# A change to a kernel

A Trainium2 kernel in raw Bass. Each change is traced through the code before it is run; then its result is given, and at the end why.

## The inputs

From the reference program:

~~~python
D_MODEL = 1024
BATCH = 1
SEQ = 512
DEPTH = 1
HEAD_DIM = 64
A_HEADS = 4
A_VDIM = 2 * HEAD_DIM
B_HEADS = 8
B_KV_HEADS = 2
B_WINDOW = 128
C_HEADS = 8
C_KV_HEADS = 2
CMP_BLOCK = 32
CMP_STRIDE = 16
CMP_HIDDEN = 256
SEL_BLOCK = 64
N_SELECT = 16
C_WINDOW = 512
MIX_WIDTH = B_HEADS * HEAD_DIM
N_BRANCH = 3
D_FF = 4 * D_MODEL
NUM_BUCKETS = 32
MAX_DISTANCE = 128
TOTAL_HEADS = A_HEADS + B_HEADS + C_HEADS
Q_BLOCK = 128
SEL_Q_BLOCK = 64
NEG_INF = -1e30
FORCE_BONUS = 1e4
EPS = 1e-6
SPLIT_SIZES = (
    A_HEADS * 2 * HEAD_DIM,
    A_HEADS * 2 * HEAD_DIM,
    A_HEADS * A_VDIM,
    B_HEADS * HEAD_DIM,
    B_KV_HEADS * HEAD_DIM,
    B_KV_HEADS * HEAD_DIM,
    C_HEADS * HEAD_DIM,
    6 * C_KV_HEADS * HEAD_DIM,
    C_HEADS * 3,
    N_BRANCH * D_MODEL,
)
IN_COLS = sum(SPLIT_SIZES)
DEPTH_2 = 2
CHUNK = 64
LEFT_CHUNKS = 8
BAND = (LEFT_CHUNKS + 1) * CHUNK
N_HEADS_A = 8
N_HEADS_C = 8
WIDTH_A = N_HEADS_A * HEAD_DIM
WIDTH_C = N_HEADS_C * HEAD_DIM
N_MOD = 9
def setup_inputs(seed=0):
    out = dict(first_inputs(seed))
    for name, value in second_inputs(seed + 1).items():
        if name != "x":
            out[name + "_2"] = value
    return out
def setup_inputs(seed=0):
    import zlib
    import numpy as np
    out = dict(_drawn_inputs(seed))
    spreads = {}
    factors = {'diff_lambda': 8.0,
     'sinks': 8.0,
     'b_ada_2': 3.755,
     'norm_gain_2': 4.495,
     'qk_gain_2': 8.0,
     'rel_bias_2': 8.0,
     'pool_scale_2': 8.0}
    for name, (base, spread) in spreads.items():
        noise = np.random.default_rng([zlib.crc32(name.encode()), seed]).standard_normal(out[name].shape)
        drawn = base * np.exp(spread * noise) if base else spread * noise
        out[name] = __import__('jax').numpy.asarray(drawn.astype(out[name].dtype))
    for name, factor in factors.items():
        out[name] = (out[name] * factor).astype(out[name].dtype)
    return out
~~~

## The kernel

This version passes the check below. Parts that the changes do not touch are left out, as marked.

~~~python
import numpy as np
import concourse.bass as bass
from concourse import mybir
from contextlib import ExitStack
from dataclasses import dataclass
F32 = mybir.dt.float32
F32R = mybir.dt.float32r
ACT = mybir.ActivationFunctionType
ALU = mybir.AluOpType
P = 128
S = 512
D = 1024
KC = D // P
TB = S // P
EPS = 1e-6
HALF = 64
CMP_N = 31
CMP_STRIDE = 16
NEG = -1e30
LAM_INIT = 0.2
V_BC = 408
SLOT = KC * P
NR = 8
NH = 6
GATES = 24
ADA = 3
MODS = 72
FFN_PARTS = (8, 8, 6)
TILES = dict(att_a=1, att_b=2, att_c=2, att_a2=2, att_c2=2)
S_SLOTS = 3
ARENA_KB = 104.25
AHEAD = 3
SM = dict(mix=0, mlp=8, gain=16, subln=24, sinks=25, pos=33, w2=65)
SM_N = 65 + 2 * 2 * HALF
LY = dict(gain=0, b_ada=24, pool=96, pool_scale=608, qk=612, f_bias=616)
LY_N = 617
CS = dict(ident=0, pair_ones=128, tri=256, window=384, chunk=512, cmask=640, valid=764, inv_count=765)
CS_N = 765 + 64
ROOTS = dict(model=(1 / D, EPS), query=(1.0, HALF * EPS), key=(1 / HALF, EPS),
             differential=(1 / (P * (1 - LAM_INIT) ** 2), EPS / (1 - LAM_INIT) ** 2))
SCORE_BANKS, T_BANK, O_BANK, SUM_BANK = (0, 1), 2, 3, 4
MIX_RING = (5, 6, 7)
UP_RING, DOWN_RING, C_BANKS = (2, 3, 0, 1), (4, 5), (6, 7)
ORDER = []
TOTAL = {}
PIECES = []
SPLITS = []
HELD = {}
READY = {}
LATER = []
RING_AT = {}
NORMS = [0]
A_FREE = [0]
ADA_AT = [0]
PLAIN_AT = dict(r1=[], f=[])
def put(*step):
    ORDER.append(step)
def tick(name, n=1):
    TOTAL[name] = TOTAL.get(name, 0) + n
    return TOTAL[name]
def take(bank):
    return HELD.get(bank)
@dataclass(eq=False)
class Piece:
    key: tuple
    cols: int
    split: int
def new_piece(key, cols, split=True):
    PIECES.append(Piece(key, cols, len(SPLITS) if split else -1))
    if split:
        SPLITS.append(len(PIECES) - 1)
    return len(PIECES) - 1
@dataclass(eq=False)
class Group:
    kind: str
    n: int
    src: str
    ring: tuple
    width: int
    pieces: object
    after: object
    block: int = -1
    ends_piece: bool = True
    bank: int = -1
    before: tuple = None
    done: tuple = None
    index: int = 0
    def place(self, c):
        per = self.n // len(self.pieces)
        return self.pieces[c // per], c % per
def mm(g, c, end):
    if c == 0:
        at = RING_AT.get(g.ring, 0)
        g.bank = g.ring[at % len(g.ring)]
        RING_AT[g.ring] = at + 1
        g.before = take(g.bank)
        HELD[g.bank] = None
        g.pieces = g.pieces()
    put("mm", g, c, end, [READY.get((g.src, i)) for i in range(c, end)])
    if end == g.n:
        if g.ends_piece:
            g.done = ("w_used", tick("w_used", len(g.pieces)))
        else:
            g.done = ("block_done", tick("block_done"))
        g.after(g)
def dense(kind, key, after, n=KC, src="h", ring=MIX_RING, width=P):
    return Group(kind, n, src, ring, width, lambda: [new_piece(key, n * width)], after)
def late(step, quanta=1):
    LATER.append([quanta, step])
def passed():
    for e in LATER:
        e[0] -= 1
    if LATER and LATER[0][0] <= 0:
        LATER.pop(0)[1]()
def flush():
    while LATER:
        passed()
def stretches(jobs):
    for job in jobs:
        if isinstance(job, Group):
            for c in range(0, job.n, 2):
                mm(job, c, min(c + 2, job.n))
                passed()
                yield min(2, job.n - c)
        else:
            job()
def run_all(jobs):
    for _ in stretches(jobs):
        pass
def weave(beats, jobs):
    total = sum(job.n for job in jobs if isinstance(job, Group))
    q, done = stretches(jobs), 0
    for k, beat in enumerate(beats):
        beat()
        while done < total * (k + 1) / len(beats):
            done += next(q, total)
    for _ in q:
        pass
    flush()
@dataclass(eq=False)
class Root:
    what: str
    gain: tuple
    dest: tuple
    src: object
    n: int = 0
    sum_before: tuple = None
    out: int = 0
def new_root(what, gain, dest, src):
    q = Root(what, gain, dest, src, tick("qk_squared"))
    for name in ("qk_summed", "qk_rooted", "qk_inverse", "qk_out"):
        assert tick(name) == q.n
    put("qsq", q)
    def rest():
        q.sum_before = take(SUM_BANK)
        HELD[SUM_BANK] = ("qk_rooted", q.n)
        put("qsum", q)
        put("qroot", q)
        if what == "differential":
            tick("br_hi")
            q.out = tick("br_lo")
            HELD[SUM_BANK] = READY[("br_a", dest[1])] = ("br_lo", q.out)
    late(rest)
    return q
def normed(key, what, gain, dest):
    def after(g):
        q = new_root(what, gain, dest, g)
        READY[dest] = q.n
        HELD[g.bank] = ("qk_out", q.n)
    return dense("normed", key, after)
def plain_out(g, dest):
    g.index = tick("plain_out")
    HELD[g.bank] = ("plain_out", g.index)
    READY[dest[0] if g.kind == "token" else dest] = g.index
    if dest[0] in PLAIN_AT:
        PLAIN_AT[dest[0]].append(g.index)
    put("plain", g, dest)
def plain(key, dest, width=P):
    return dense("plain", key, lambda g: plain_out(g, dest), width=width)
def token_groups(key, cols, tensor):
    held = []
    def pieces():
        if not held:
            held.extend(new_piece(key + (k,), 2 * cols) for k in range(4))
        return held
    return [Group("token", KC, "h", MIX_RING, cols, pieces, lambda g: plain_out(g, (tensor, g.block)), b, b == TB - 1)
            for b in range(TB)]
@dataclass(eq=False)
class Norm:
    which: tuple
    sq: tuple
    sum: int
    spread: int
    nt: tuple
    n: int
    squares: dict
    scales: dict
    sum_before: tuple = None
    spread_before: tuple = None
    used: int = 0
def new_norm(which, sq, total, spread, nt):
    NORMS[0] += 1
    return Norm(which, sq, total, spread, nt, NORMS[0], {}, {})
FFN_NORM = ((2, 3), 0, 1, (4, 5))
MIX_NORM = ((0, 1), 2, 3, (0, 1))
def norm_square(m, c):
    b = m.sq[c % 2]
    n = tick("n_squared")
    assert tick("n_added") == n
    m.squares[c] = (n, take(b), READY[("x", c)])
    HELD[b] = ("n_added", n)
    put("nsq", m, c)
def norm_rest(m, firsts):
    for name in ("n_summed", "n_rooted", "n_inverse", "n_spread"):
        assert tick(name) == m.n
    m.sum_before, HELD[m.sum] = take(m.sum), ("n_rooted", m.n)
    m.spread_before = take(m.spread)
    m.used = TOTAL.get("w_used", 0)
    put("nroot", m)
    def scale(c):
        b = m.nt[c % 2]
        n = tick("n_scaled")
        assert tick("h_hi") == n and tick("h_lo") == n
        m.scales[c] = (n, take(b))
        HELD[b] = READY[("h", c)] = ("h_lo", n)
        put("nscale", m, c)
    scale(0)
    scale(1)
    put("nlow", m, 0)
    for c in range(KC):
        if c + 2 < KC:
            scale(c + 2)
            if c + 2 == KC - 1:
                HELD[m.spread] = ("n_scaled", m.scales[KC - 1][0])
        if c + 1 < KC:
            put("nlow", m, c + 1)
        for g in firsts:
            mm(g, c, c + 1)
@dataclass(eq=False)
class Bias:
    n: int
    kind: str
    layer: int
    pair: int
    freed: int = 0
    loaded: int = 0
    masked: int = 0
@dataclass(eq=False)
class Unit:
    kind: str
    layer: int
    pair: int
    half: int
    i: int
    br: str
    lo: int
    blocks: int
    start: bool
    stop: bool
    first: bool
    last: bool
    bias: Bias
    n: int = 0
    bank: int = 0
    s_before: tuple = None
    t_before: tuple = None
    o_before: tuple = None
    need: int = 0
    need_v: int = 0
STAGES = [("att_a", 0), ("att_b", 0), ("att_c", 0), ("att_a2", 0), ("att_c2", 0), ("att_a2", 1), ("att_c2", 1)]
BIASES = [Bias(4 * n + p, k, l, p) for n, (k, l) in enumerate(STAGES) for p in range(4)]
Q_AT = dict(att_a="r0", att_b="r1", att_c="r2", att_a2="r0", att_c2="r2")
V_AT = dict(att_a="v0", att_b="v_bc", att_c="v_bc", att_a2="v0", att_c2="v1")
OUT_AT = dict(att_b="br_b", att_c="br_c", att_a2="br_a", att_c2="br_c")
MASKS = dict(att_a=((3 * P, "tri"),), att_b=((2 * P, "window"), (3 * P, "tri")), att_c=((3 * P, "tri"),),
             att_a2=((3 * P, "chunk"),), att_c2=())
def units_of(kind, layer):
    def of(half, i):
        if kind == "att_c":
            return [(half, i, "win", 0, i + 1), (half, i, "sel", 0, i + 1), (half, i, "cmp", 0, 0)]
        lo = max(0, i - 1) if kind == "att_b" else 0
        return [(half, i, "one", lo, i + 1 - lo)]
    small_first, large_first = (0, 3, 1, 2), (3, 0, 2, 1)
    one = [u for i in small_first for u in of(0, i)]
    if kind == "att_a":
        order = [u for i in small_first for half in (0, 1) for u in of(half, i)]
    else:
        order = [u for two in zip(one, [u for i in large_first for u in of(1, i)]) for u in two]
    out = []
    for pair in range(4):
        units = order[::-1] if pair % 2 else order
        same = [(u[1], kind != "att_a" and u[0]) for u in units]
        bias = BIASES[4 * STAGES.index((kind, layer)) + pair]
        out += [Unit(kind, layer, pair, *u, same.index(w) == j, w not in same[j + 1:], j == 0, j == len(units) - 1,
                     bias) for j, (u, w) in enumerate(zip(units, same))]
    return out
def load_bias(n, freed):
    if n < len(BIASES):
        BIASES[n].freed = freed
        BIASES[n].loaded = tick(f"bias_loaded{n % 2}", 16 * TILES[BIASES[n].kind])
        put("bias", BIASES[n])
def mask_bias(n):
    if n < len(BIASES) and MASKS[BIASES[n].kind]:
        BIASES[n].masked = tick("bias_masked")
        put("mask", BIASES[n])
def keys_of(u):
    if u.kind == "att_b":
        return ("k5", 0)
    if u.kind == "att_c":
        return ("k5", 1 if u.br == "sel" else 2)
    return (Q_AT[u.kind], 4 + u.pair)
def attend(kind, layer):
    units = units_of(kind, layer)
    n = len(units)
    masks = []
    def begin(j):
        if 0 <= j - 1 < n:
            put("prob", units[j - 1])
        if 0 <= j < n:
            u = units[j]
            u.n = tick("scores")
            for name in ("row_max", "exps", "probs", "transposed", "pt_copied", "pv"):
                assert tick(name) == u.n
            u.bank = SCORE_BANKS[u.n % 2]
            u.s_before = take(u.bank)
            HELD[u.bank] = ("row_max", u.n)
            u.need = max(READY[(Q_AT[kind], u.pair)], READY[keys_of(u)])
            put("score", u)
            if u.last:
                load_bias(u.bias.n + 2, u.n)
                masks.append([3, u.bias.n + 2])
        for e in list(masks):
            e[0] -= 1
            if e[0] == 0:
                masks.remove(e)
                mask_bias(e[1])
    def turn(j):
        if 0 <= j < n:
            units[j].t_before = take(T_BANK)
            HELD[T_BANK] = ("pt_copied", units[j].n)
            put("turn", units[j])
# ... lines 342 to 359 left out
def compress():
    hidden = []
    for kv in (0, 1):
        for hid in (0, 1):
            def after(g, kv=kv, hid=hid):
                g.index = tick("cmp_gelu")
                HELD[g.bank] = ("cmp_gelu", g.index)
                put("cgelu", g, kv, hid)
            def pieces(kv=kv, hid=hid):
                return [new_piece(("cmp", kv, hid, m), KC * P, split=False) for m in (0, 1)]
            hidden.append(Group("cmph", CMP_STRIDE, f"cmp_x{kv}", MIX_RING, P, pieces, after))
    def gather(kv):
        for j in range(CMP_STRIDE):
            READY[(f"cmp_x{kv}", j)] = ("cmp_gathered", kv + 1)
        tick("cmp_gathered")
        put("cgather", kv, TOTAL["w_used"])
    def out(kv):
        g = Group("cmpo", 1, "", MIX_RING, P, None, None)
        at = RING_AT[MIX_RING]
        RING_AT[MIX_RING] = at + 1
        g.bank = MIX_RING[at % len(MIX_RING)]
        g.before = take(g.bank)
        tick("cmp_out")
# ... lines 383 to 390 left out
        def rest():
            g.done = take(SUM_BANK)
            HELD[SUM_BANK] = ("cmp_inv", 1)
            for name in ("cmp_sq", "cmp_sum", "cmp_inv", "cmp_root", "kc_done"):
                tick(name)
            put("ckey", g)
# ... lines 397 to 401 left out
        def gated(g):
            g.index = tick("gate_sig")
            HELD[g.bank] = ("gate_sig", g.index)
            put("sig", g)
        def summed(g, d=d):
            g.index = tick("y_read")
            HELD[g.bank] = ("y_read", g.index)
            if mode == "last":
                n = tick("m_hi")
                assert tick("m_lo") == n
                HELD[g.bank] = READY[("m", d)] = ("m_lo", n)
            put("ymul", g, d, mode)
# ... lines 414 to 416 left out
    def product(g):
        n = tick("product")
        assert tick("act_hi") == n and tick("act_lo") == n
        HELD[g.bank] = READY[("a", slot)] = ("act_lo", n)
        put("prod", g, n, slot, A_FREE[0])
    def gated(g):
        g.index = tick("gated")
        HELD[g.bank] = ("gated", g.index)
        put("gate", g, ffn)
        if not ffn:
            product(g)
# ... lines 428 to 430 left out
def down_groups(keys, n, src, res, norm=None):
    out = []
    for d in range(KC):
        def after(g, d=d):
            g.index = tick("x_added")
            HELD[g.bank] = READY[("x", d)] = ("x_added", g.index)
            put("xadd", g, d, res)
            if src == "a":
                A_FREE[0] = g.done[1]
            if norm:
                norm_square(norm, d)
        out.append(dense("down", keys[d], after, n=n, src=src, ring=DOWN_RING))
    return out
def ada_load():
    m = ADA_AT[0]
    ADA_AT[0] += 1
    tick(f"ada_loaded{m % 2}", 16)
    put("adaload", m)
def ada_sum(m, stop):
    assert tick("ada_used") == m + 1
    HELD[C_BANKS[0]] = HELD[C_BANKS[1]] = ("ada_used", m + 1)
    put("adasum", m)
    if ADA_AT[0] < stop:
        ada_load()
def with_ada(jobs, loads, stop, coefs):
    def step(m):
        ada_sum(m, stop)
        if m + 1 == stop:
            for one in coefs:
                put("coef", *one)
    out = list(jobs)
    for i, m in reversed(list(enumerate(loads))):
        out.insert((i + 1) * len(jobs) // (len(loads) + 1), lambda m=m: step(m))
    return out
def cond():
    for b in C_BANKS:
        put("cwait", take(b))
    tick("cond_done")
    put("cond")
def mlp(m):
    for part in range(4):
# ... lines 472 to 479 left out
        nxt = new_norm((0, 0), *FFN_NORM) if last else None
        jobs = groups + down_groups([("md", part, d) for d in range(KC)], KC, "a", "one", nxt)
        run_all(with_ada(jobs, range(4 * part, 4 * part + 4), 16, ((0, 0), (1, 0))))
    flush()
    return nxt
def ffn(l, n, m, nxt):
    at = 0
    ada = 16 * (l + 1) if n == 0 else None
    for part, chunks in enumerate(FFN_PARTS):
# ... lines 489 to 491 left out
        if part == 0:
            norm_rest(m, groups[:3])
            groups = groups[3:]
            if ada is not None:
# ... lines 496 to 498 left out
                ada_load()
        jobs = groups + down_groups([("fd", l, n, part, d) for d in range(KC)], chunks, "a", (l, 2 * n),
                                    nxt if part == 2 else None)
        if ada is not None:
            loads = (range(0, 6), range(6, 12), range(12, 16))[part]
            jobs = with_ada(jobs, [ada + i for i in loads], ada + 16, ((l, 1), (l, 2)))
        run_all(jobs)
        at += chunks
    flush()
def pool_steps(g):
    def shift(step):
        put("pshift", g, step)
    def last():
        tick("pool_in")
        put("plast", g)
    def product():
        at = RING_AT[MIX_RING]
        RING_AT[MIX_RING] = at + 1
        b = MIX_RING[at % len(MIX_RING)]
        n = tick("pool_mm")
        hi, lo = tick("br_hi"), tick("br_lo")
        put("pool", g, b, take(b), n, hi, lo)
        HELD[b] = READY[("br_b", g)] = ("br_lo", lo)
    return [lambda s=s: shift(s) for s in range(g + 1)] + [last], product
def forget():
    tick("forget_dve", 3)
    tick("forget_act", 2)
    tick("cum_stored", 16)
    put("forget")
def layer(l, m):
# ... lines 529 to 533 left out
    norm_rest(mix, order[:2])
    run_all(order[2:] + token_groups((l, "va"), S, "v0"))
    flush()
    u = [plain((l, "u", g), ("r1", g)) for g in range(4)]
    f = plain((l, "f"), ("f",), width=8)
    q = [normed((l, "qc", i), "query", (l, 2), ("r2", i)) for i in range(4)]
    k = [normed((l, "kc", i), "key", (l, 3), ("r2", 4 + i)) for i in range(4)]
    steps = [pool_steps(g) for g in range(4)]
    jobs = [f, u[0], forget, u[1], *steps[0][0], u[2], steps[0][1], *steps[1][0], u[3], steps[1][1]]
    chain = [s for ss, prod in steps[2:] for s in ss + [prod]]
    rest = [q[0], k[0], q[1], k[1], q[2], k[2], q[3], k[3]] + token_groups((l, "vc"), S, "v1")
    for i, g in enumerate(rest):
        jobs.append(g)
        jobs += chain[2 * i:2 * i + 2] if i < 11 else chain[2 * i:]
    weave(attend("att_a2", l), jobs)
    weave(attend("att_c2", l), merge((l + 1, 1), "br_b", "set") + merge((l + 1, 0), "br_a", "mid"))
    if l == 0:
        tick("cond_loaded", 16)
        put("condload")
    run_all(merge((l + 1, 2), "br_c", "last"))
    flush()
    nxt = new_norm((l, 2), *FFN_NORM)
    run_all(down_groups([("wo", l + 1, d) for d in range(KC)], KC, "m", (l, 1), nxt))
    flush()
    after = new_norm((1, 0), *FFN_NORM) if l == 0 else None
    ffn(l, 1, nxt, after)
    return after
def plan():
# ... lines 562 to 576 left out
    mask_bias(1)
    run_all(order[2:] + token_groups(("av",), S, "v0"))
    flush()
    b = [normed(("bq", i), "query", ("small", "gain", 2), ("r1", i)) for i in range(4)]
    ks = [normed(("bk",), "key", ("small", "gain", 3), ("k5", 0)),
# ... lines 582 to 593 left out
    put("condload")
    run_all(merge((0, 2), "br_c", "last"))
    flush()
    m = new_norm(("mlp",), *FFN_NORM)
    run_all(down_groups([("wo", 0, d) for d in range(KC)], KC, "m", "half", m))
    flush()
    m = mlp(m)
    for l in range(2):
        m = layer(l, m)
plan()
for name in ("w_hi", "w_lo"):
    TOTAL[name] = len(SPLITS)
SEMS = sorted(TOTAL)
AT = []
for p in PIECES:
    AT.append((AT[-1] if AT else 0) + p.cols * P)
def pool_order():
    split, used = 0, 0
    def ready():
        nonlocal split
        while split < len(SPLITS) and SPLITS[split] < used + NR and (split < NH or SPLITS[split - NH] < used):
            yield "split", split
            split += 1
    yield from ready()
    for step in ORDER:
        if step[0] == "mask":
            yield step
        if step[0] == "mm" and step[3] == step[1].n and step[1].ends_piece:
            used += len(step[1].pieces)
            yield from ready()
class Engine:
    def __init__(self, eng, sem, chain):
        self.e, self.sem, self.chain, self.n, self.seen = eng, sem, chain, 0, {}
    def wait_ge(self, name, n):
        if n > self.seen.get(name, 0):
            self.e.wait_ge(self.sem[name], n)
            self.seen[name] = n
    def wait_at(self, at):
        if at:
            self.wait_ge(*at)
    def settle(self):
        self.n += 1
        self.e.wait_ge(self.sem[self.chain], self.n)
def build(nc, x_in, weights, ada, first_small, layer_small, biases, lam_in, c_in, consts, out):
    ctx = ExitStack()
    with ctx:
        def sb(name, shape, dt=F32):
            return ctx.enter_context(nc.sbuf_tensor(name, shape, dt))
# ... lines 642 to 670 left out
        tri_16 = sb("tri_16", [P, P], mybir.dt.bfloat16)
        eps_t = sb("eps_t", [P, len(ROOTS)])
        arena = sb("arena", [P, int(ARENA_KB * 256)])
        first_byte = nc.sbuf_base - int(ARENA_KB * 1024)
        def at(name, kb, shape, dt=F32):
            assert kb * 1024 + int(np.prod(shape[1:])) * 4 <= ARENA_KB * 1024, name
            return nc.alloc_sbuf_tensor_at(name, shape, dt, offset=first_byte + int(kb * 1024))
# ... lines 678 to 708 left out
        psum = ctx.enter_context(nc.psum_tensor("psum", [P, 8 * S], F32))
        def root_of(what):
            n = list(ROOTS).index(what)
            return dict(scale=ROOTS[what][0], bias=eps_t[:, n:n + 1])
        def bank(b, n=S):
            return psum[:, b * S:b * S + n]
        def col(t, c, n=1):
            return t[:, c:c + n]
        def norm_coefs(which):
            if len(which) == 1:
                return col(small, SM[which[0]], KC), zeros
            l, n = which
            return norm_a[:, l, n, :], mod[:, l, 3 * n * KC:3 * n * KC + KC]
        def gain_of(gain):
            if gain[0] == "small":
                return col(small, SM[gain[1]] + gain[2])
            return lay[:, gain[0], LY["qk"] + gain[1]:LY["qk"] + gain[1] + 1]
        def res_of(which, d):
            if which == "half":
                return plain_res[:, 0:1]
            if which == "one":
                return plain_res[:, 1:2]
            l, n = which
            return res[:, l, n, d:d + 1]
# ... lines 733 to 735 left out
        cum_dram = nc.dram_tensor("cum_dram", (8, S), F32).ap()
# ... lines 737 to 739 left out
        sem = {n: ctx.enter_context(nc.semaphore(n)) for n in names}
        block = ctx.enter_context(nc.Block())
        @block.sync
        def _(sp):
            E = Engine(sp, sem, "out_done")
# ... lines 745 to 756 left out
        def _(pool):
            E = Engine(pool, sem, "pool_chain")
# ... lines 759 to 770 left out
            def split(h):
                p = SPLITS[h]
                n = PIECES[p].cols
                piece, high = raw[:, p % NR, 0:n], w_hi[:, h % NH, 0:n]
                if h >= NH:
                    E.wait_ge("w_used", SPLITS[h - NH] + 1)
                E.wait_ge(f"loaded{p % NR}", 16 * (p // NR + 1))
                nc.gpsimd.tensor_tensor(high, piece, ones[:, 0:1].to_broadcast([P, n]), ALU.mult)\
                    .then_inc(sem["w_hi"], 1)
                E.wait_ge("w_hi", h + 1)
                nc.gpsimd.tensor_tensor(w_lo[:, p % NR, 0:n], piece, high.bitcast(F32), ALU.subtract)\
                    .then_inc(sem["w_lo"], 1)
            def mask(b):
# ... lines 784 to 786 left out
                for t in range(TILES[b.kind]):
                    for m, (at_col, name) in enumerate(MASKS[b.kind]):
                        tile = bias_t[:, slot, t, at_col:at_col + P]
                        ins = nc.gpsimd.tensor_tensor(tile, tile, cst[:, CS[name]:CS[name] + P], ALU.add)
                        if t == TILES[b.kind] - 1 and m == len(MASKS[b.kind]) - 1:
                            ins.then_inc(sem["bias_masked"], 1)
                        else:
# ... lines 794 to 801 left out
        def _(pe):
            E = Engine(pe, sem, None)
            mm = nc.tensor.matmul
            def mm3(dst, lh, ll, rh, rl, first, last):
                mm(dst, lh, rh, start=first, stop=False)
                mm(dst, lh, rl, start=False, stop=False)
                return mm(dst, ll, rh, start=False, stop=last)
            def products(g, c0, end, needs):
                for c in range(c0, end):
# ... lines 811 to 821 left out
                    else:
# ... lines 823 to 828 left out
                        else:
                            ins = mm3(psum[0:g.width, g.bank * S:(g.bank + 1) * S], wh, wl, hi[:, c, :], lo[:, c, :],
                                      first, last)
                    if g.ends_piece and t == g.n // len(g.pieces) - 1:
                        ins.then_inc(sem["w_used"], 1)
                    elif last:
                        ins.then_inc(sem["block_done"], 1)
            def norm_spread(m):
                E.wait_ge("n_added", m.squares[KC - 1][0])
                E.wait_at(m.sum_before)
                for b in range(TB):
                    ins = mm(psum[:, m.sum * S + b:m.sum * S + b + 1], n_sum[:, b * P:(b + 1) * P], ones[:, 0:1],
                             start=True, stop=True)
                ins.then_inc(sem["n_summed"], 1)
# ... lines 843 to 848 left out
            def root_sum(q):
                E.wait_ge("qk_squared", q.n)
                E.wait_at(q.sum_before)
                lhs = ones[:] if q.what == "differential" else pair_ones
                mm(bank(SUM_BANK), lhs, sq_t[:, q.n % 2, :], start=True, stop=True).then_inc(sem["qk_summed"], 1)
# ... lines 854 to 871 left out
            def turn(u):
                E.wait_ge("probs", u.n)
                E.wait_at(u.t_before)
                t_bank, s = bank(T_BANK), s_sb[:, u.n % S_SLOTS, :]
                if u.br == "cmp":
                    nc.tensor.transpose(t_bank[0:CMP_N, 0:P], s[:, 0:CMP_N], ident).then_inc(sem["transposed"], 1)
                    return
                for b in range(u.blocks):
                    ins = nc.tensor.transpose(t_bank[:, b * P:(b + 1) * P], s[:, b * P:(b + 1) * P], ident)
                ins.then_inc(sem["transposed"], 1)
# ... lines 882 to 920 left out
            for step in ORDER:
# ... lines 922 to 939 left out
                elif what == "ckey":
                    E.wait_ge("cmp_sq", 1)
                    E.wait_at(step[1].done)
                    mm(bank(SUM_BANK, CMP_N), pair_ones, cmp_s[:, 0, :], start=True, stop=True)\
                        .then_inc(sem["cmp_sum"], 1)
# ... lines 945 to 951 left out
        def _(act):
            E = Engine(act, sem, "act_chain")
            fn = nc.scalar.activation
            def norm(m):
                E.wait_ge("n_summed", m.n)
                fn(n_root[:], psum[:, m.sum * S:m.sum * S + TB], ACT.Sqrt, **root_of("model"))\
                    .then_inc(sem["n_rooted"], 1)
            def norm_high(m, c):
                n, _ = m.scales[c]
                E.wait_ge("n_scaled", n)
                E.wait_ge("w_used", m.used)
                fn(h_hi[:, c, :], bank(m.nt[c % 2]), ACT.Identity, bias=norm_coefs(m.which)[1][:, c:c + 1])\
                    .then_inc(sem["h_hi"], 1)
            def root_square(q):
                if q.n > 2:
                    E.wait_ge("qk_summed", q.n - 2)
                if q.what == "differential":
                    E.wait_ge("pv", q.src.n)
                    src = bank(O_BANK)
                else:
                    E.wait_at(q.src.done)
                    src = bank(q.src.bank)
                fn(sq_t[:, q.n % 2, :], src, ACT.Square).then_inc(sem["qk_squared"], 1)
                if q.what == "differential":
                    fn(region["r0"][:, q.dest[1], :], src, ACT.Copy).then_inc(sem["oa_copied"], 1)
            def root(q):
                E.wait_ge("qk_summed", q.n)
                if q.n > 2:
                    E.wait_ge("qk_out", q.n - 2)
                fn(rs_t[:, q.n % 2, :], bank(SUM_BANK), ACT.Sqrt, **root_of(q.what)).then_inc(sem["qk_rooted"], 1)
                if q.what == "differential":
                    E.wait_ge("qk_out", q.n)
                    fn(branch["br_a"][:, q.dest[1], :], bank(SUM_BANK), ACT.Copy).then_inc(sem["br_hi"], 1)
            def plain(g, dest):
                E.wait_at(g.done)
                if dest[0] == "f":
                    fn(f_t[:, 0, :], psum[0:8, g.bank * S:(g.bank + 1) * S], ACT.Copy).then_inc(sem["plain_out"], 1)
                elif dest[0] in values:
                    fn(values[dest[0]][:, dest[1], :], bank(g.bank, g.width), ACT.Copy).then_inc(sem["plain_out"], 1)
                else:
                    fn(region[dest[0]][:, dest[1], :], bank(g.bank), ACT.Copy).then_inc(sem["plain_out"], 1)
            def exps(u):
                w = CMP_N if u.br == "cmp" else u.blocks * P + (u.kind == "att_b")
                s = s_sb[:, u.n % S_SLOTS, 0:w]
                r = u.n % 4
                E.wait_ge("row_max", u.n)
                fn(s, s, ACT.Exp, bias=neg_max[:, r:r + 1], accum_out=row_sum[:, r:r + 1]).then_inc(sem["exps"], 1)
            def turned(u):
                E.wait_ge("transposed", u.n)
                if u.n > 2:
                    E.wait_ge("pv", u.n - 2)
                rows, w = (CMP_N, P) if u.br == "cmp" else (P, u.blocks * P)
                fn(pt_sb[0:rows, u.n % 2, 0:w], psum[0:rows, T_BANK * S:T_BANK * S + w], ACT.Copy)\
                    .then_inc(sem["pt_copied"], 1)
            def bias(b):
                if b.freed:
                    E.wait_ge("row_max", b.freed)
                if b.kind == "att_c2":
                    E.wait_ge("cum_stored", 16 * (b.layer + 1))
                for t in range(TILES[b.kind]):
                    if b.kind == "att_c2":
                        src = cum_dram[2 * b.pair + t:2 * b.pair + t + 1, :].to_broadcast([P, S])
                    else:
                        tile0 = dict(att_a=0, att_b=4, att_c=12, att_a2=20)[b.kind] + 8 * b.layer
                        src = biases[tile0 + TILES[b.kind] * b.pair + t, :, :]
                    act.dma_start(bias_t[:, b.n % 2, t, :], src).then_inc(sem[f"bias_loaded{b.n % 2}"], 16)
            def forget():
                n = 3 * forgets[0]
                E.wait_ge("forget_dve", n + 1)
                fn(f_t[:, 1, :], f_t[:, 0, :], ACT.Abs).then_inc(sem["act_chain"], 1)
                E.settle()
                fn(f_t[:, 1, :], f_t[:, 1, :], ACT.Exp, scale=-1.0).then_inc(sem["act_chain"], 1)
                E.settle()
                fn(f_t[:, 1, :], f_t[:, 1, :], ACT.Ln, bias=1.0).then_inc(sem["forget_act"], 2)
                E.wait_ge("forget_dve", n + 3)
                act.dma_start(cum_dram, f_t[:, 2, :]).then_inc(sem["cum_stored"], 16)
                forgets[0] += 1
            forgets, conds = [0], [0]
            for step in ORDER:
# ... lines 1031 to 1069 left out
                elif what == "cgelu":
                    _, g, kv, hid = step
                    E.wait_at(g.done)
                    if kv:
                        E.wait_ge("cmp_out", 1)
# ... lines 1075 to 1085 left out
                elif what == "sig":
                    g = step[1]
                    if g.index > 2:
                        E.wait_ge("y_read", g.index - 2)
                    E.wait_at(g.done)
                    fn(sig_t[:, g.index % 2, :], bank(g.bank), ACT.Tanh, scale=0.5).then_inc(sem["gate_sig"], 1)
                elif what == "ymul" and step[3] == "last":
# ... lines 1093 to 1095 left out
                elif what == "gate":
                    g, gated = step[1:]
                    if g.index > 2:
                        E.wait_ge("product", g.index - 2)
                    E.wait_at(g.done)
                    fn(g_sb[:, g.index % 2, :], bank(g.bank), ACT.Silu if gated else ACT.Relu)\
                        .then_inc(sem["gated"], 1)
# ... lines 1103 to 1129 left out
        def _(dve):
            E = Engine(dve, sem, "dve_chain")
            v = nc.vector
            def norm_scale(m, c):
                n, before = m.scales[c]
                E.wait_at(before)
                v.scalar_tensor_tensor(bank(m.nt[c % 2]), x[:, c, :], norm_coefs(m.which)[0][:, c:c + 1],
                                       bank(m.spread), ALU.mult, ALU.mult).then_inc(sem["n_scaled"], 1)
            def norm_low(m, c):
                n, _ = m.scales[c]
                E.wait_ge("h_hi", n)
                v.scalar_tensor_tensor(h_lo[:, c, :], bank(m.nt[c % 2]), norm_coefs(m.which)[1][:, c:c + 1],
                                       h_hi[:, c, :].bitcast(F32), ALU.add, ALU.subtract).then_inc(sem["h_lo"], 1)
# ... lines 1143 to 1231 left out
            def cmp_key(g):
                E.wait_ge("cmp_sum", 1)
                v.tensor_scalar(cmp_s[:, 1, :], bank(SUM_BANK, CMP_N), 1.0 / HALF, EPS, ALU.mult, ALU.add)\
                    .then_inc(sem["dve_chain"], 1)
                E.settle()
                v.reciprocal(cmp_s[:, 1, :], cmp_s[:, 1, :]).then_inc(sem["cmp_inv"], 1)
                E.wait_ge("cmp_root", 1)
                v.scalar_tensor_tensor(kc_sb[:], bank(g.bank, CMP_N), col(small, SM["gain"] + 5), cmp_s[:, 0, :],
                                       ALU.mult, ALU.mult).then_inc(sem["kc_done"], 1)
            def merge(g, d, mode):
                sig, y, m = sig_t[:, g.index % 2, :], bank(g.bank), merged[:, d, :]
                E.wait_ge("gate_sig", g.index)
                E.wait_at(g.done)
                if mode == "set":
                    v.scalar_tensor_tensor(m, sig, 1.0, y, ALU.add, ALU.mult).then_inc(sem["y_read"], 1)
# ... lines 1247 to 1256 left out
            def ada_sum(m):
                E.wait_ge("cond_done", 2 if m >= 32 else 1)
                E.wait_ge(f"ada_loaded{m % 2}", 16 * (m // 2 + 1))
                l, c = (m // 8, ADA * (m % 8)) if m < 16 else ((m - 16) // 16, 3 * KC + ADA * (m % 16))
                for t in range(ADA):
                    part = ada_t[:, m % 2, t, :]
                    ins = v.tensor_tensor_reduce(out=part, in0=part, in1=c_bcast, scale=1.0, scalar=0.0, op0=ALU.mult,
                                                 op1=ALU.add, accum_out=mod_raw[:, l, c + t:c + t + 1])
                ins.then_inc(sem["ada_used"], 1)
# ... lines 1266 to 1279 left out
            def pool_shift(g, step):
                n = 4 * pools[0] + g
                src = region["r1"][:, g, :] if step == 0 else pool_s[:, (step - 1) % 2, :]
                dst, sh = pool_s[:, step % 2, :], 2 ** step
                E.wait_ge("plain_out", PLAIN_AT["r1"][n])
                v.tensor_copy(dst[:, 0:sh], src[:, 0:sh]).then_inc(sem["dve_chain"], 1)
                E.settle()
                v.tensor_tensor(dst[:, sh:S], src[:, sh:S], src[:, 0:S - sh], ALU.add).then_inc(sem["dve_chain"], 1)
                E.settle()
# ... lines 1289 to 1318 left out
            for step in ORDER:
# ... lines 1320 to 1379 left out
                elif what == "prod":
                    _, g, n, slot, _ = step
                    E.wait_ge("gated", n)
                    E.wait_at(g.done)
                    v.tensor_tensor(bank(g.bank), g_sb[:, n % 2, :], bank(g.bank), ALU.mult)\
                        .then_inc(sem["product"], 1)
# ... lines 1386 to 1388 left out
                elif what == "xadd":
                    _, g, d, which = step
                    E.wait_at(g.done)
                    v.scalar_tensor_tensor(x[:, d, :], bank(g.bank), res_of(which, d), x[:, d, :], ALU.mult, ALU.add)\
                        .then_inc(sem["x_added"], 1)
# ... lines 1394 to 1410 left out
def tiles_of(w):
    k, n = w.shape
    return w.reshape(k // P, P, n).transpose(1, 0, 2).reshape(P, -1)
def bucket(dist):
    n = np.maximum(dist, 0)
    large = 16 + (np.log(np.maximum(n, 1).astype(np.float32) / np.float32(16)) / np.float32(np.log(8.0))
                  * np.float32(16)).astype(np.int32)
    return np.where(n < 16, n, np.minimum(large, 31))
def kernel(x, w_in, qk_gain, diff_lambda, diff_subln, sinks, cmp_pos, cmp_w1, cmp_w2, w_branch, w_out,
# ... lines 1420 to 1455 left out
    def mix(tag, w_gate, w_branch, w_out):
        for d in range(KC):
            c = slice(d * P, (d + 1) * P)
            blocks["wo", tag, d] = tiles_of(w_out[:, c])
            for n in range(3):
                blocks["g", tag, n, d] = tiles_of(w_gate[:, n * D + d * P:n * D + (d + 1) * P])
                blocks["y", tag, n, d] = tiles_of(w_branch[n][:, c])
# ... lines 1463 to 1469 left out
    for l in range(2):
# ... lines 1471 to 1478 left out
        for n in (0, 1):
            for i in range(sum(FFN_PARTS)):
                c = slice(P * i, P * (i + 1))
                blocks["fg", l, n, i] = tiles_of(ffn_w_gate_2[l, n][:, c])
# ... lines 1483 to 1490 left out
    def cols(v):
        return v.reshape(-1, P).T
    def both(v):
        return np.concatenate([v.T, v.T], axis=0)
# ... lines 1495 to 1525 left out
    aps = {k: nc.dram_tensor(k + "_dram", v.shape, F32, kind="ExternalInput").ap() for k, v in ins.items()}
    out = nc.dram_tensor("out_dram", (P, KC, S), F32, kind="ExternalOutput").ap()
# ... lines 1528 to 1532 left out
~~~

## The check

Each version is built for the chip and then run in the instruction-level simulator with its race detector on. The run must end, and the outputs must be finite and agree with the reference within bounds. A version can fail by a data race, a semaphore race, a deadlock, NaN or inf, wrong values, a read of memory that it has not written, or a refusal by the build. The simulator fills memory that was never written with NaN and refuses most reads of bytes that still belong to an earlier tile.

## Change 1, to the kernel above

~~~diff
--- before.py
+++ after.py
@@ -128,14 +128,12 @@
     for _ in stretches(jobs):
         pass
 def weave(beats, jobs):
-    total = sum(job.n for job in jobs if isinstance(job, Group))
-    q, done = stretches(jobs), 0
     for k, beat in enumerate(beats):
         beat()
-        while done < total * (k + 1) / len(beats):
-            done += next(q, total)
-    for _ in q:
-        pass
+        if k % 6 == 5:
+            passed()
+    flush()
+    run_all(jobs)
     flush()
 @dataclass(eq=False)
 class Root:
~~~

### Trace

1. The diff has one hunk, in `weave`. It drops `total`, the generator `q` and the inner `while done < ...` loop that spread job stretches between beats. All beats now run first, with `passed()` on every sixth, then `flush()`, then `run_all(jobs)`, then the old `flush()`. No buffer, bank or shape changes. What changes is the order of entries in `ORDER`, which the tensor, activation and vector engines walk, together with the `HELD`, `READY` and `LATER` bookkeeping made in that order.

2. First question: do deferred steps in `LATER` still run in time? `new_root` puts `qsq` and defers `rest`, which puts `qsum` and `qroot`. `root_square` waits `qk_summed` at `q.n - 2`. An attention pair in `att_a` has 4 blocks times 2 halves, 8 units, and the root's destination index is per pair, so about one root appears per 24 beats. `passed()` at k = 5, 11, 17, 23, 29 drops a quantum of 1 to 0 and pops that step. The place where `attend` creates the root is among the left-out lines, so the exact beat is unseen; a pop every 6 beats against a root every 24 leaves at most one pending. The new `flush()` drains the rest before any job. Nothing is found here.

3. Next, do jobs suffer from being moved behind all beats? Inside `run_all`, `stretches` still calls `passed()` after every two chunks, so `normed` roots are released as before. Bank waits come from `take(bank)` at the time of the put, and `MIX_RING` (5, 6, 7) is disjoint from banks 0 to 4 used by attention, apart from `SUM_BANK`, whose holder is recomputed at each `rest`. The job side looks consistent.

4. Do beats use something that a job of the same weave produces? `score` needs `READY[(Q_AT[kind], u.pair)]` and the keys. For `att_a2` these lie in `r0`; the visible jobs of that weave write `r1`, `f`, `r2` and `v1`. Lines 529 to 533, which make the `r0` groups, are left out, but `order[2:]` is run before the weave, so no lookup is shown to fail.

5. Bias loads are the other thing beats put. At `if u.last:` the call is `load_bias(u.bias.n + 2, u.n)`. `BIASES` numbers a stage `4 * n + p`: `att_a2` of layer 0 is stage 3, numbers 12 to 15, and `att_c2` of layer 0 is 16 to 19. Pair 0 of `att_a2` requests 14 and pair 1 requests 15, both from the `biases` tensor. Pair 2 is number 14 and requests 16, an `att_c2` bias, while the `att_a2` beats are still running. Pair 3 requests 17.

6. What does number 16 wait for? On the activation queue, `bias(b)` has `if b.kind == "att_c2": E.wait_ge("cum_stored", 16 * (b.layer + 1))`, here 16. The DMA then reads `cum_dram`.

7. Who raises `cum_stored`? The printed increment is `act.dma_start(cum_dram, f_t[:, 2, :]).then_inc(sem["cum_stored"], 16)`, inside the activation engine's own `forget`. `put("forget")` is the third entry of `jobs` in `weave(attend("att_a2", l), jobs)`: `[f, u[0], forget, u[1], ...]`. Before the change, two groups of 8 chunks sufficed to reach it in the early beats, ahead of pair 2's last unit near beat 70. Now `run_all(jobs)` places it after every beat.

8. So the activation stream holds `bias` 16 (wait `cum_stored` >= 16), then the remaining beats, then `forget` (the DMA that adds 16). The semaphore stands at 0, since `tick("cum_stored", 16)` happens once per layer and this is layer 0. The engine's instruction stream is consumed in order, and the wait sits ahead of the only printed producer on that same stream. Could another engine free it? The vector engine's share of `forget` raises `forget_dve`; it cannot start the store.

9. The stall spreads. Activation never issues the `exps` and `turned` of later units, so the tensor engine waits on `probs` or `pt_copied`, the vector engine on `exps`, and the pool on weights being used. No timeout or alternate route appears in the printed code.

10. Remaining places: the first-layer weaves contain no `att_c2` load, because `att_b` and `att_c` biases come from the input tensor. `mask_bias` for `att_c2` is skipped since `MASKS` is empty. `weave(attend("att_c2", l), merge(...))` requests `att_a2` biases or numbers past the list, which do not depend on `cum_stored`. `pool_order` interleaves masks and splits by use counts and remains buildable.

11. Weighing: the later jobs suggest no new overlap, and no race is shown. The inverted order of `bias` 16 and `forget` on one in-order queue holds on every schedule, and is reached in the first `att_a2` stage. The forecast is a hang there.

Verdict before the run: it deadlocks (chance of passing: 3 in 100).

### Result

The version deadlocked.

~~~text
DeadlockException: Deadlock detected!
simulate(): machine quiescent with 29 timeline(s) still parked — deadlock:
  Core 0: ACT waits for an instruction of its own.
  Core 0: ACT is stuck at I-23301 (DMACopy, kernel.py:1015): cum_stored (Sem121) is 0 and must be >= 16. ACT I-23368 (DMACopy, kernel.py:1025) would add 16, but comes 42 instructions after this wait, on the same engine; 1 more instruction would add to it.
~~~

## Trying a fix

Step 8 found this fault: I-23301 is the `cum_dram` read in `bias`, needing `cum_stored` >= 16; I-23368, 42 instructions later on ACT, is the store in `forget`. The repair must issue `f` and `forget` before the `att_a2` beats; `weave` can stay as changed.

~~~diff
--- before.py
+++ after.py
@@ -538,5 +538,6 @@
     k = [normed((l, "kc", i), "key", (l, 3), ("r2", 4 + i)) for i in range(4)]
     steps = [pool_steps(g) for g in range(4)]
-    jobs = [f, u[0], forget, u[1], *steps[0][0], u[2], steps[0][1], *steps[1][0], u[3], steps[1][1]]
+    run_all([f, forget])
+    jobs = [u[0], u[1], *steps[0][0], u[2], steps[0][1], *steps[1][0], u[3], steps[1][1]]
     chain = [s for ss, prod in steps[2:] for s in ss + [prod]]
     rest = [q[0], k[0], q[1], k[1], q[2], k[2], q[3], k[3]] + token_groups((l, "vc"), S, "v1")
~~~

In both layers the store now precedes the `att_c2` loads on ACT, and `f` needs only the finished `h`. `r1` indices keep their order, and every count stays the same. The new risks are an overlap of `f_t` with storage named in left-out lines, and a fault in the later `att_c2` or layer 1 stages that the hang hid. Earlier weaves finished under the same change, so a pass is likely. Chance of passing: 86 in 100.

The patched version passed the check.

The pass confirms that `forget` ahead of the `att_a2` beats is enough, and that the later stages hide no second failure in this check; the patched version was not run on a chip. The patch cures the fault. It takes `f` and `forget` out of the beats-first order; the other jobs stay behind the beats. The "must" of the try is too strict: any place ahead of the load of bias 16 in the ACT stream would remove this wait cycle, as the order of the passing kernel shows. The worry about `f_t` was a guess at left-out lines and showed no fault.

## Why change 1 failed

The rule follows from the code and the run: on one in-order stream, a wait must not come before a producer on that stream without whose increment it cannot reach its count. The passing kernel emitted `forget` after two job groups, among the early beats, ahead of pair 2's last unit. The Trainium skill's page "DMA: Bandwidth & Descriptors" places a DMA's wait on the issuing sequencer before dispatch, so a chip would hang too (not run).

The trace in hindsight. Steps 5 to 8 decided it.

Step 10 is false where it says the `att_c2` weave "requests `att_a2` biases or numbers past the list, which do not depend on `cum_stored`". In layer 0 pairs 0 and 1 are numbers 16 and 17 and request 18 and 19, both `att_c2`, so they need the count 16 as well, although `E.wait_ge` emits no new wait once 16 is in `seen`; only 18 and 19 request `att_a2` numbers 20 and 21. Those loads come after `forget` in either order, and in the patched version too, so the verdict stands.

Step 2 rested on left-out lines of `attend`. Step 9's chain over the other engines is likely; the message names only ACT.

To carry over. When a change reorders the emission of steps into one shared order, check for each wait that every producer that it needs on the same engine is still emitted before it, and include the waits of loads prefetched for a later stage.
